# A change to a kernel

A Trainium2 kernel in raw Bass. Each change is traced through the code before it is run; then its result is given, and at the end why.

## The inputs

From the reference program:

~~~python
D_MODEL = 2048
BATCH = 1
SEQ = 256
DEPTH = 1
N_META = 16
CONV_W = D_MODEL // 2
N_CONV_GROUPS = 16
CONV_K = 3
RWKV_W = D_MODEL // 2
HEAD_N = 64
N_RWKV_HEADS = RWKV_W // HEAD_N
DECAY_LORA = 96
AAA_LORA = 96
GATE_LORA = 256
D_FF = 5632
FFN_K = 3
RMS_EPS = 1e-6
GN_EPS = 64e-5
DECAY_SCALE = math.exp(-0.5)
CONV_COLS = 3 * CONV_W
RWKV_COLS = 3 * RWKV_W + DECAY_LORA + AAA_LORA + GATE_LORA
IN_COLS = CONV_COLS + RWKV_COLS
N_MIXERS = 4
HEAD_DIM = 64
N_HEADS = D_MODEL // HEAD_DIM
N_KV_HEADS = N_HEADS // 4
GQA_GROUP = N_HEADS // N_KV_HEADS
WINDOW = 128
Q_BLOCK = 128
DIFF_HEADS = D_MODEL // (2 * HEAD_DIM)
DIFF_V_DIM = 2 * HEAD_DIM
HGRN_HEAD_DIM = 128
HGRN_HEADS = D_MODEL // HGRN_HEAD_DIM
HGRN_CHUNK = 64
IDX_HEADS = 16
IDX_DIM = 64
TOPK_MAX = 256
CONV_WIDTH = 3
NUM_BUCKETS = 32
MAX_DISTANCE = 128
N_SWA = len(range(0, DEPTH, N_MIXERS))
N_DIFF = len(range(1, DEPTH, N_MIXERS))
N_HGRN = len(range(2, DEPTH, N_MIXERS))
SWA_IN = sum(SWA_SPLITS)
def setup_inputs(seed=0):
    out = dict(first_inputs(seed))
    for name, value in second_inputs(seed + 1).items():
        if name != "x":
            out[name + "_2"] = value
    return out
def setup_inputs(seed=0):
    import zlib
    import numpy as np
    out = dict(_drawn_inputs(seed))
    spreads = {}
    factors = {'w_decay_up': 8.0, 'k_k': 7.489, 'ln_x_b': 3.223, 'swa_sinks_2': 5.346}
    for name, (base, spread) in spreads.items():
        noise = np.random.default_rng([zlib.crc32(name.encode()), seed]).standard_normal(out[name].shape)
        drawn = base * np.exp(spread * noise) if base else spread * noise
        out[name] = __import__('jax').numpy.asarray(drawn.astype(out[name].dtype))
    for name, factor in factors.items():
        out[name] = (out[name] * factor).astype(out[name].dtype)
    return out
~~~

## The kernel

This version passes the check below. Parts that the changes do not touch are left out, as marked.

~~~python
import math
from contextlib import ExitStack
import numpy as np
import concourse.bass as bass
from concourse import mybir
F32 = mybir.dt.float32
F32R = mybir.dt.float32r
ALU = mybir.AluOpType
ACT = mybir.ActivationFunctionType
P = 128
D = 2048
KT = D // P
SEQ = 256
N_META = 16
L = SEQ + N_META
# ... lines 16 to 18 left out
RT = RW // P
HEAD = 64
# ... lines 21 to 49 left out
C = 64
CHUNK_LENGTHS = [64, 64, 64, 64, 16]
LEVELS = [6, 6, 6, 6, 4]
SLOTS_OF = [["gram", "turn"] + [part + str(l) for l in range(1, LEVELS[c]) for part in "PJ"] + ["update", "output"]
# ... lines 54 to 81 left out
for _ab in WEAVE:
    _parts = []
    for _k in _ab:
        _parts.append(range(_n, _n + _k))
        _n += _k
    WEAVE_FILL.append(_parts)
    WEAVE_USED.append([[WEAVE_FIRST + x // 2 for x in part if x % 2] for part in _parts])
# ... lines 89 to 100 left out
def program(nc, d):
    with ExitStack() as ctx:
        def sem(name):
            return ctx.enter_context(nc.semaphore(name))
# ... lines 105 to 124 left out
        LENT = base[0] - 4 * L
# ... lines 126 to 144 left out
        pe1 = region("pe1", [P, RT, C + 1], 108032)
        pinv = region("pinv", [P, RT, C], 110112)
        fac = [region("fac0", [P, RT, 2, C], 112160), region("fac1", [P, RT, 2, C], 116256)]
        bk = region("bk", [P, RT, 2, C], 120352)
        lmask = region("lmask", [P, 6, C], 124448)
        gmask = region("gmask", [P, 2, C], 125984)
        identc = region("identc", [P, C], 126496)
# ... lines 152 to 154 left out
        kn = region("kn", [P, RT, L], 8704)
# ... lines 156 to 166 left out
        def chunk_buffer(name):
            t = region(name, [P, RT, C], _o[0])
            _o[0] += 4 * RT * C
            return t
        ga, gak, grb, grk = chunk_buffer("ga"), chunk_buffer("gak"), chunk_buffer("grb"), chunk_buffer("grk")
        am = [chunk_buffer("am0"), chunk_buffer("am1")]
        ub, vb, bt, kt = chunk_buffer("ub"), chunk_buffer("vb"), chunk_buffer("bt"), chunk_buffer("kt")
# ... lines 174 to 178 left out
        tt = at("tt", [P, RT, C], F32, LENT)
        tn = at("tn", [P, RT, C], F32, LENT + 4 * RT * C)
        qb = at("qb", [P, RT, C], F32, LENT + 8 * RT * C)
        zb = at("zb", [P, RT, C], F32, LENT + 12 * RT * C)
        st = region("st", [P, RT, C], 52224)
# ... lines 184 to 187 left out
        ysq = [region("ysq", [P, RT, C], 95200)] * 3 + [kt, bt]
# ... lines 189 to 202 left out
        vt = region("vt", [P, 2, 512], 76800)
        bias = region("bias", [P, N_HEADS, SEQ], 80896)
        yy = region("yy", [P, KT, 2, SEQ], 113664, F32R)
        y2h, y2l = yy[:, :, 0], yy[:, :, 1]
        SINKW = 2 * (QB + 1) + QB
        sc = region("sc", [P, 2, 2, SINKW], 146432)
        pr = region("pr", [P, 2, 2, SINKW], 152608)
        pt = region("pt", [P, 2, 6, QB], 158784)
        _o = [LENT + 16 * L]
        small = []
        for name, shape in (("sinks", [P, N_HEADS]), ("nsinks", [P, N_HEADS]), ("negmax", [P, 2, 2, 2]),
                            ("rowsum", [P, 2, 2, 2]), ("rdenom", [P, 2, 2, 2])):
            small.append(at(name, shape, F32, _o[0]))
            _o[0] += 4 * int(np.prod(shape[1:]))
        sinks, nsinks, negmax, rowsum, rdenom = small
        mix2 = region("mix2", [P, KT, SEQ], 52224)
        ps = ctx.enter_context(nc.psum_tensor("ps", [P, 8, 512], F32))
        landed = [sem(f"landed{i}") for i in range(RING)]
        high_ready, low_ready, chunk_used = sem("high_ready"), sem("low_ready"), sem("chunk_used")
        vec_landed, consts, h_again, lora_landed = sem("vec_landed"), sem("consts"), sem("h_again"), sem("lora_landed")
        h_landed = [sem(f"h_landed{i}") for i in range(8)]
        vec_rest, spare_ready = sem("vec_rest"), sem("spare_ready")
        bias_stored, bias_landed, erow_ready, sinks_landed = (sem("bias_stored"), sem("bias_landed"),
                                                              sem("erow_ready"), sem("sinks_landed"))
        bias_mm = sem("bias_mm")
        x_high, x_low, h_ready = sem("x_high"), sem("x_low"), sem("h_ready")
        sq_ready, sq_added = sem("sq_ready"), sem("sq_added")
        last_sq, gained, eps_ready = sem("last_sq"), sem("gained"), sem("eps_ready")
        column_ready, row_done, row_again = sem("column_ready"), sem("row_done"), sem("row_again")
        tile_done = sem("tile_done")
        ss_done, root_ready, rstd_ready = sem("ss_done"), sem("root_ready"), sem("rstd_ready")
        group_read = sem("group_read")
        cv_ready, sg_ready, av_ready, act_high, act_low = (sem("cv_ready"), sem("sg_ready"), sem("av_ready"),
                                                           sem("act_high"), sem("act_low"))
        dve_step, z_edge_zero = sem("dve_step"), sem("z_edge_zero")
        yv_ready, y_high, y_low = sem("yv_ready"), sem("y_high"), sem("y_low")
        z_ready = sem("z_ready")
# ... lines 240 to 245 stand in the diff
        kt_ready, vb_ready, bt_ready, tn_ready, tt_ready = (sem("kt_ready"), sem("vb_ready"), sem("bt_ready"),
                                                            sem("tn_ready"), sem("tt_ready"))
        am_ready, q_done, q_ready, dn_done, dt_done = (sem("am_ready"), sem("q_done"), sem("q_ready"), sem("dn_done"),
                                                       sem("dt_done"))
        z_done, zb_ready, u_done, u_ready, s_done, st_ready, y_done, y_ready = (
            sem("z_done"), sem("zb_ready"), sem("u_done"), sem("u_ready"), sem("s_done"), sem("st_ready"),
            sem("y_done"), sem("y_ready"))
        keys_ready, bonus_keys_ready, bonus_done, bonus_ready = (sem("keys_ready"), sem("bonus_keys_ready"),
                                                                 sem("bonus_done"), sem("bonus_ready"))
        centered, ysq_ready, spread_done, yroot_ready = (sem("centered"), sem("ysq_ready"), sem("spread_done"),
                                                         sem("yroot_ready"))
        yn_ready, yg_ready, gup_landed, taps_done = sem("yn_ready"), sem("yg_ready"), sem("gup_landed"), sem("taps_done")
        ups_ready = sem("ups_ready")
        v_turned, vt_ready, q_first = sem("v_turned"), sem("vt_ready"), sem("q_first")
        nsinks_ready, sink_ready, s_ready, sc_ready, p_ready, sum_ready, pn_ready = (
            sem("nsinks_ready"), sem("sink_ready"), sem("s_ready"), sem("sc_ready"), sem("p_ready"), sem("sum_ready"),
            sem("pn_ready"))
        p_turned, pt_ready, o_done, o_high, o_low = (sem("p_turned"), sem("pt_ready"), sem("o_done"),
                                                     sem("o_high"), sem("o_low"))
        G0, n = {}, 0
        for name, groups, _ in PROJECTIONS:
            G0[name] = n
            n += groups
        scratch = nc.dram_tensor("bias_rows", [N_HEADS, 384], F32, kind="Internal").ap()
        def vcol(name, i):
            return vec[:, bass.ds(VEC[name] + i, 1)]
        def over(ap, tiles):
            return ap.unsqueeze(1).broadcast_to([ap.shape[0], tiles, ap.shape[1]])
        SUMS = [("w_in", L), ("w_out", LG), ("gate_up", LG), ("down", SEQ),
                ("in2", SEQ), ("out2", SEQ), ("up2", SEQ), ("down2", SEQ)]
        SUM = {name: s for s, (name, _) in enumerate(SUMS)}
        TOKENS = dict(SUMS)
        OUTPUTS = ("w_out", "down", "out2", "down2")
        POST_GAIN = {"w_out": "g_post_mix", "down": "g_post_ffn", "out2": "norm1", "down2": "norm3"}
        WIDE = ("down", "out2", "down2")
        SQUARES = {name: KT - 2 if name in OUTPUTS else KT for name in SUM}
        SQ0 = {name: sum(SQUARES[x] for x, _ in SUMS[:s]) for name, s in SUM.items()}
# ... lines 283 to 295 left out
        N_RC = len(CHUNK_LENGTHS)
        T0 = [sum(CHUNK_LENGTHS[:c]) for c in range(N_RC)]
        LAST = N_RC - 1
        TA = T0[LAST - 1]
        TILE_HALF = [slice(0, 4), slice(4, 8)]
        def level(c, l):
            return sum(LEVELS[:c]) + l + 1
        def inner(c, l):
            return sum(LEVELS[:c]) - c + l
        def turned_level(c, l):
            return sum(LEVELS[:c]) - c + l + 1
        def not_last(c, l):
            return sum(LEVELS[:c]) - 2 * c + l
        def bank(b):
            return ps[:, b, :].rearrange("p (f t) -> p f t", f=RT)
        def grams(b):
            return ps[:, b:b + 2, :].rearrange("p b (f x t) -> p (b f) x t", f=4, x=2)
        HEAD_ROWS = [slice(0, HEAD), slice(HEAD, P)]
        block = ctx.enter_context(nc.Block())
        @block.sync
        def _(sp):
            def tiles_in(j):
                sp.dma_start(h[:, 2 * j:2 * j + 2, :], d["ht"][:, 2 * j:2 * j + 2, :]).then_inc(h_landed[j], 16)
            constants = [(ones, "ones", consts), (table, "table", consts), (onehot, "onehot", consts),
                         (maskrow, "maskrow", consts), (ident, "ident", consts), (bones, "bones", consts),
                         (aup, "aup", lora_landed), (wdu, "wdu", lora_landed), (reset, "reset", lora_landed),
                         (lmask, "lmask", lora_landed), (gmask, "gmask", lora_landed), (identc, "identc", lora_landed),
# ... lines 323 to 357 left out
        def _(pool):
# ... lines 359 to 365 left out
            for s, (name, n) in enumerate(SUMS):
# ... lines 367 to 391 left out
                for c, m in enumerate(CHUNK_LENGTHS):
# ... lines 393 to 395 left out
                    if c:
                        pool.wait_ge(b_turned, c)
                    if m < C:
                        pool.memset(bk[:], 0.0).then_inc(zeroed, 1)
                        pool.wait_ge(zeroed, 1)
                    pool.tensor_tensor(bk[:, :, 0, 0:m], b_[:, :, t0:t0 + m], pinv[:, :, 0:m], ALU.mult).then_inc(bk_ready, 1)
                    pool.wait_ge(bk_ready, 2 * c + 1)
                    pool.tensor_tensor(bk[:, :, 1, 0:m], z[:, 4:12, 1 + t0:1 + t0 + m], pinv[:, :, 0:m],
# ... lines 404 to 406 left out
        def _(act):
            def high(n, slot):
# ... lines 409 to 415 left out
                act.activation(wh[:, slot], raw[:, slot], ACT.Copy).then_inc(high_ready, 1)
# ... lines 417 to 427 left out
            def take_root(name):
                act.wait_ge(ss_done, SUM[name] + 1)
                if name in OUTPUTS:
# ... lines 431 to 437 left out
                    act.activation(rstd_post[:, 0:n], ps[:, 2, 0:n], ACT.Copy).then_inc(rstd_ready, 1)
# ... lines 439 to 442 left out
            def x_tile(name, k, t0, gain):
                n = TOKENS[name]
                act.activation(x_halves(name)[0][:, k, 0:n], h[:, k, t0:t0 + n], ACT.Copy, scale=vcol(gain, k)).then_inc(x_high, 1)
# ... lines 446 to 468 left out
            def mix_group(name, g, src, n):
# ... lines 470 to 481 left out
                if name in WIDE:
                    b = 4 * (g % 2)
                    act.wait_ge(chunk_used, FIRST[name] + (g + 1) * CHUNKS[name])
                    act.activation(second[:], ps[:, b:b + 4, SEQ:2 * SEQ], ACT.Copy).then_inc(second_ready, 1)
# ... lines 486 to 489 left out
                for k in range(4 * g, 4 * g + 4):
                    act.activation(src[:, k, :], src[:, k, :], ACT.Copy, scale=vcol(POST_GAIN[name], k)).then_inc(gained, 1)
            def kept(name):
                return min(FIRST[name] + 4 * CHUNKS[name] + RING - 1, N_CHUNKS)
            def plain(name, evacuate, skipped=0, stops={}, ahead=0, late=0):
                first, per = FIRST[name], CHUNKS[name]
                for g in range(skipped, GROUPS[name]):
# ... lines 497 to 505 left out
                    head = min(count, 1)
                    highs(start, head, start % RING)
                    if g and g - 1 not in stops:
                        evacuate(g - 1)
                    if count - head > 8:
                        more(start + head, count - head)
                    else:
                        highs(start + head, count - head, (start + head) % RING)
# ... lines 514 to 535 left out
            act.wait_ge(z_ready, 1)
# ... lines 537 to 561 left out
            act.activation(rkr[:], kn[:], ACT.Square).then_inc(pre_act, 1)
# ... lines 563 to 579 left out
            def refill(s):
                g = ENDED.get(s - 2)
                if g in (9, 12):
                    half = (g - 9) // 3
                    act.wait_ge(yv_ready, half + 1)
                    act.activation(ych[:, TILE_HALF[half]], bg[:], ACT.Copy).then_inc(y_high, 1)
                for n in USED[s]:
                    high(n + RING, n % RING)
            def squares_of_y(c):
                n, t0, b = CHUNK_LENGTHS[c], T0[c], bank(7)
                act.wait_ge(centered, c + 1)
                act.activation(ysq[c][:, :, 0:n], b[:, :, 0:n], ACT.Square)
                act.activation(kn[:, :, t0:t0 + n], b[:, :, 0:n], ACT.Copy).then_inc(ysq_ready, 1)
            def spread_of_y(c):
                n = CHUNK_LENGTHS[c]
                act.wait_ge(spread_done, c + 1)
                act.activation(ysq[c][:, :, 0:n], bank(7)[:, :, 0:n], ACT.Sqrt, scale=1.0 / HEAD,
                               bias=gn_eps[:, 0:1]).then_inc(yroot_ready, 1)
            def gates(half):
                act.wait_ge(pre_pe, 7 + half)
                act.wait_ge(bk_ready, 2 * N_RC)
                act.activation(gate[:, TILE_HALF[half]], ps[:, 0:4, 0:LG], ACT.Copy)
                for f in range(4 * half, 4 * half + 4):
                    last = act.activation(gatew[:, f], ps[:, f % 4, 0:LG], ACT.Copy, scale=vcol("ln_w", f))
                last.then_inc(pre_act, 1)
            for c in range(N_RC):
                n, t0 = CHUNK_LENGTHS[c], T0[c]
                refill(SLOT[c, "gram"])
                if c < LAST:
                    act.wait_ge(k_turned, c + 1)
                    act.activation(kt[:], bank(6), ACT.Copy).then_inc(kt_ready, 1)
                act.wait_ge(vb_turned, c + 1)
                act.activation(vb[:], bank(4), ACT.Copy).then_inc(vb_ready, 1)
                if c < LAST:
                    act.wait_ge(b_turned, c + 1)
                    act.activation(bt[:], bank(5), ACT.Copy).then_inc(bt_ready, 1)
                refill(SLOT[c, "turn"])
                for l in range(1, LEVELS[c]):
                    act.wait_ge(q_done, inner(c, l))
                    act.activation(qb[:], bank(4), ACT.Copy).then_inc(q_ready, 1)
                    if l == 1:
                        act.wait_ge(z_done, c + 1)
                        act.activation(zb[:], bank(7), ACT.Copy).then_inc(zb_ready, 1)
                    if l == 2 and c:
                        squares_of_y(c - 1)
                    if l == 3 and c:
                        spread_of_y(c - 1)
                    if l == 2 and c < LAST:
                        decays(c + 1)
                    if c == LAST and l >= 2:
                        gates(l - 2)
                    refill(SLOT[c, f"P{l}"])
                    refill(SLOT[c, f"J{l}"])
                act.wait_ge(u_done, c + 1)
# ... lines 634 to 640 stand in the diff
                    act.dma_start(gup[:], d["gup"]).then_inc(gup_landed, 16)
            act.wait_ge(yg_ready, 1)
            act.activation(yrh[:, :, 0:TA - TG], yg[:, :, 0:TA - TG], ACT.Copy).then_inc(y_high, 1)
            squares_of_y(LAST)
            refill(SLOT[LAST, "center"])
            spread_of_y(LAST)
            refill(SLOT[LAST, "var"])
            act.wait_ge(yg_ready, 2)
            act.activation(yrh[:, :, TA - TG:LG], yg[:, :, TA - TG:LG], ACT.Copy).then_inc(y_high, 1)
            act.dma_start(h[:], d["ht"]).then_inc(h_again, 16)
            plain("w_out", lambda g: mix_group("w_out", g, mix, LG), ahead=4, late=4)
            take_root("w_out")
            def residual_tile(name, k, t0, gain, base):
                act.wait_ge(h_ready, base + k + 1)
                x_tile(name, k, t0, gain)
            def feed_forward(name, block2):
                first = FIRST[name]
                P0 = PAIRS if block2 else 0
                def gated(p):
                    if not (isinstance(p, int) and p + P0 == 0):
                        act.wait_ge(av_ready, p + P0)
                    act.wait_ge(cv_ready, p + P0 + 1)
                    act.activation(sg[:], cv[:], ACT.Silu).then_inc(sg_ready, 1)
                def activated(p):
                    act.wait_ge(av_ready, p + P0 + 1)
                    act.activation(acth[:, bass.ds(p * 4, 4), :], av[:], ACT.Copy).then_inc(act_high, 1)
                def low_halves(p, half):
                    act.wait_ge(chunk_used, p * 16 + (first + 8 + 8 * half))
                    act.wait_ge(group_read, p * 2 + (G0[name] + half - 1))
                    act.wait_ge(rstd_ready, SUM[name] + 1)
                    act.activation(ups[half][:], ps[:, 4 * half:4 * half + 4, SEQ:2 * SEQ], ACT.Copy).then_inc(ups_ready, 1)
                def pair(p):
                    if block2:
                        highs(p * 16 + (first + 12), 1)
                        low_halves(p, 0)
                        highs(p * 16 + (first + 13), 2, 1)
                        gated(p)
# ... lines 678 to 705 left out
            act.activation(vt[:], ps[:, 6:8, :], ACT.Copy).then_inc(vt_ready, 1)
# ... lines 707 to 719 left out
            def turn_out(i):
# ... lines 721 to 723 left out
                act.activation(pt[:, i % 2].rearrange("p t q -> p (t q)"),
                               ps[:, 6:8, :].rearrange("p b n -> p (b n)")[:, 0:6 * QB], ACT.Copy).then_inc(pt_ready, 1)
            def out_high(i):
                act.wait_ge(o_done, i + 1)
                act.activation(y2h[:, i], ps[:, 7, SEQ:2 * SEQ], ACT.Copy).then_inc(o_high, 1)
# ... lines 729 to 749 left out
        def _(dve):
# ... lines 751 to 801 left out
            def plain(name, evacuate, skipped=0, stops={}, middles={}, ahead=0, late=0):
                first, per = FIRST[name], CHUNKS[name]
                for g in range(skipped, GROUPS[name]):
# ... lines 805 to 812 left out
                    head = min(count, 1)
                    lows(start, head, start % RING)
                    if g and g - 1 not in stops:
                        evacuate(g - 1)
                    if count - head > 8:
                        more(start + head, count - head)
                    elif g in middles:
                        lows(start + head, 3, (start + head) % RING)
                        middles[g]()
                        lows(start + head + 3, count - head - 3, (start + head + 3) % RING)
                    else:
                        lows(start + head, count - head, (start + head) % RING)
# ... lines 825 to 853 left out
            def z_shift(g):
                dve.wait_ge(group_read, g + 1)
                if g:
                    dve.wait_ge(z_ready, g)
# ... lines 858 to 863 left out
                last.then_inc(z_ready, 1)
            def keys():
                dve.wait_ge(z_ready, 3)
                for f in range(RT):
                    last = dve.tensor_scalar(kn[:, f], z[:, 4 + f, 1:L + 1], vcol("k_k", f), None, ALU.mult)
# ... lines 869 to 886 left out
            def inverse_lengths(c, half):
                n, t0 = CHUNK_LENGTHS[c], T0[c]
                part = rkr[:, TILE_HALF[half], t0:t0 + n]
                dve.wait_ge(pre_act, 9)
                dve.tensor_scalar(part, part, 1e-12, None, ALU.max).then_inc(dve_step, 1)
                dve.wait_ge(dve_step, steps.add())
                dve.reciprocal(part, part).then_inc(dve_step, 1)
                steps.add()
            def unit_keys(c):
                n, t0 = CHUNK_LENGTHS[c], T0[c]
                dve.wait_ge(dve_step, steps.n)
                dve.scalar_tensor_tensor(kn[:, :, t0:t0 + n], kn[:, :, t0:t0 + n], -1.0, rkr[:, :, t0:t0 + n], ALU.mult,
                                         ALU.mult).then_inc(dve_step, 1)
                dve.wait_ge(dve_step, steps.add())
                dve.scalar_tensor_tensor(b_[:, :, t0:t0 + n], kn[:, :, t0:t0 + n], -1.0, b_[:, :, t0:t0 + n], ALU.mult,
                                         ALU.mult).then_inc(keys_ready, 1)
            def factors(c):
# ... lines 904 to 907 left out
                if n < C:
                    dve.memset(dst[:, :, :, n:C], 0.0)
                dve.tensor_copy(pend[:, c], pe1[:, :, n])
                dve.tensor_tensor(dst[:, :, 0, 0:n], kn[:, :, t0:t0 + n], pe1[:, :, 0:n], ALU.mult)
# ... lines 912 to 954 left out
            def conv_read(s):
# ... lines 956 to 958 left out
                half, part = divmod(g - 7, 3)
                dve.wait_ge(chunk_used, 8 * (g + 1))
                if part == 2:
# ... lines 962 to 965 left out
                else:
                    if half:
                        dve.wait_ge(taps_done, half)
                    dve.tensor_tensor((hg if part else cg)[:], ps[:, 0:4, 0:LG + 2], over(rstd[:, TG - 2:L], 4),
                                      ALU.mult).then_inc(group_read, 1)
            def conv_rest(s):
                for age in range(4):
# ... lines 973 to 975 left out
                    half, part = divmod(g - 7, 3)
                    if part == 1 and age == 0:
# ... lines 978 to 980 left out
                    elif part == 1 and age == 1:
# ... lines 982 to 986 left out
                    elif part == 1:
# ... lines 988 to 998 left out
                    elif part == 2 and age == 0:
# ... lines 1000 to 1002 left out
                    elif part == 2 and age == 2:
# ... lines 1004 to 1012 left out
            def level_matrix(c, l):
                if l == 2:
                    dve.wait_ge(tt_ready, level(c, 0))
                dve.tensor_tensor(am[l % 2][:], ga[:], over(lmask[:, l], RT), ALU.mult).then_inc(am_ready, 1)
            def bonus_keys(c):
                now = slice(1 + T0[c], 1 + T0[c] + CHUNK_LENGTHS[c])
                zr = z[:, 12:20, now]
# ... lines 1020 to 1022 left out
                dve.tensor_tensor(zr, zr, z[:, 4:12, now], ALU.mult).then_inc(bonus_keys_ready, 1)
            def bonuses(c, b):
                n, now = CHUNK_LENGTHS[c], slice(1 + T0[c], 1 + T0[c] + CHUNK_LENGTHS[c])
                dve.wait_ge(bonus_done, c + 1)
                dve.tensor_tensor(z[:, 20:28, now], z[:, 20:28, now], bank(b)[:, :, 0:n], ALU.mult).then_inc(bonus_ready, 1)
            def inverse_spread(c, half):
                part = ysq[c][:, TILE_HALF[half], 0:CHUNK_LENGTHS[c]]
                dve.wait_ge(yroot_ready, c + 1)
                dve.reciprocal(part, part).then_inc(dve_step, 1)
                steps.add()
            def unit_y(c):
                n, t0 = CHUNK_LENGTHS[c], T0[c]
                dve.wait_ge(dve_step, steps.n)
                dve.tensor_tensor(kn[:, :, t0:t0 + n], kn[:, :, t0:t0 + n], ysq[c][:, :, 0:n], ALU.mult).then_inc(yn_ready, 1)
# ... lines 1037 to 1044 left out
            def gated(t0, t1, units):
                out = yg[:, :, t0 - TG:t1 - TG]
                dve.wait_ge(yn_ready, units)
                dve.tensor_tensor(out, kn[:, :, t0:t1], gatew[:, :, t0 - TG:t1 - TG], ALU.mult).then_inc(dve_step, 1)
                dve.wait_ge(dve_step, steps.add())
                dve.tensor_tensor(out, out, z[:, 20:28, 1 + t0:1 + t1], ALU.add).then_inc(yg_ready, 1)
            for c in range(N_RC):
# ... lines 1052 to 1056 left out
                dve.tensor_tensor(gak[:], grams(6)[:, :, 0], over(gmask[:, 0], RT), ALU.mult)
                dve.tensor_tensor(grk[:], grams(6)[:, :, 1], over(gmask[:, 1], RT), ALU.mult).then_inc(k_masked, 1)
                dve.wait_ge(gram_done, 2 * c + 2)
                dve.tensor_tensor(am[0][:], grams(4)[:, :, 0], over(lmask[:, 0], RT), ALU.mult).then_inc(am_ready, 1)
                dve.tensor_copy(ga[:], grams(4)[:, :, 0]).then_inc(dve_step, 1)
                ga_step = steps.add()
                dve.tensor_tensor(grb[:], grams(4)[:, :, 1], over(gmask[:, 1], RT), ALU.mult).then_inc(b_masked, 1)
                if c == 0:
                    z_shift(6)
                dve.wait_ge(am_ready, level(c, 0))
                dve.tensor_tensor(tt[:], am[0][:], over(identc[:], RT), ALU.add).then_inc(tt_ready, 1)
# ... lines 1068 to 1072 left out
                dve.wait_ge(am_turned, c + 1)
                dve.tensor_tensor(tn[:], bank(7), over(identc[:], RT), ALU.add).then_inc(tn_ready, 1)
                if c:
                    bonus_keys(c - 1)
                if c == LAST:
                    bonus_keys(c)
                refill(s)
                for l in range(1, LEVELS[c]):
# ... lines 1081 to 1084 left out
                    if l == 3 and c < LAST:
# ... lines 1086 to 1097 left out
                    if l < LEVELS[c] - 1:
                        dve.wait_ge(dn_done, not_last(c, l))
                        dve.wait_ge(tn_ready, turned_level(c, l - 1))
                        dve.tensor_tensor(tn[:], tn[:], bank(5), ALU.add).then_inc(tn_ready, 1)
                    dve.wait_ge(dt_done, inner(c, l))
                    dve.wait_ge(tt_ready, level(c, l - 1))
                    dve.tensor_tensor(tt[:], tt[:], bank(6), ALU.add).then_inc(tt_ready, 1)
                    if c and l == 3:
                        inverse_spread(c - 1, 0)
                    if 0 < c < LAST and l == 4:
# ... lines 1108 to 1113 left out
                if c == LAST:
# ... lines 1115 to 1121 left out
                if c < LAST:
                    dve.wait_ge(s_done, c + 1)
                    ends = pend[:, c].unsqueeze(2).broadcast_to([P, RT, C])
                    if c:
                        dve.wait_ge(st_ready, c)
                        dve.tensor_tensor(st[:], st[:], bank(5), ALU.add).then_inc(dve_step, 1)
                        dve.wait_ge(dve_step, steps.add())
                    dve.tensor_tensor(st[:], st[:] if c else bank(5), ends, ALU.mult).then_inc(st_ready, 1)
                else:
                    gated_bonus(TG, TA, LAST - 1)
                    gated(TG, TA, LAST - 1)
                refill(s)
            s = SLOT[LAST, "center"]
# ... lines 1135 to 1139 left out
            s = SLOT[LAST, "var"]
            gated_bonus(TA, L, N_RC)
            refill(s)
            inverse_spread(LAST, 0)
            inverse_spread(LAST, 1)
            unit_y(LAST)
# ... lines 1146 to 1310 left out
            def head(i, e):
                return 4 * (2 * (i // 4) + e) + i % 4
            def scores(i):
# ... lines 1314 to 1317 left out
                for e in range(2):
                    rev = bias[:, head(i, e), ::-1]
                    sink = nsinks[:, head(i, e):head(i, e) + 1]
# ... lines 1321 to 1375 left out
        def _(pe):
# ... lines 1377 to 1401 left out
            def chunks_of(name, n0, slot0, parity, moving, n, rows, before=None):
                per = CHUNKS[name]
                for c in rows:
                    pe.wait_ge(low_ready, n0 + (c - rows[0] + 1))
                    slot = (slot0 + c - rows[0]) % RING
# ... lines 1407 to 1482 left out
            def per_tile(b, half, lhs, rhs, n, parts=1):
                for i in range(4):
                    f = 4 * half + i
                    for k in range(parts):
                        last = pe.matmul(ps[:, b + i, 0:n], lhs(f, k), rhs(f, k), start=(k == 0), stop=(k == parts - 1))
                last.then_inc(pre_pe, 1)
            def head_lengths(half):
                for i in range(4):
                    for rows in HEAD_ROWS:
                        last = pe.matmul(ps[rows, 4 + i, 0:L], bones[rows, rows], rkr[rows, 4 * half + i, :], start=True, stop=True)
# ... lines 1493 to 1504 left out
            pe.wait_ge(z_ready, 1)
# ... lines 1506 to 1529 left out
            group("w_in", 5, 1, x_of(L), L)
            pe.wait_ge(group_read, 5)
            group("w_in", 6, 0, x_of(L), L)
            def x_conv(k):
                return xh[:, k, TG - 2:L], xl[:, k, TG - 2:L]
            def y_of(k):
                if k < RT:
                    return ych[:, k, :], ycl[:, k, :]
                return yrh[:, k - RT, :], yrl[:, k - RT, :]
            def fill(s):
                for x in FILL[s]:
                    n, kk = FIRST_FILL + x // 2, x % 2
                    if x < 96:
                        g, k = 7 + x // 16, x % 16
                        if k == 0:
                            pe.wait_ge(group_read, g)
                        (hi, lo), width = x_conv(k), LG + 2
                    else:
                        k = x - 96
                        if k == 0:
                            pe.wait_ge(pre_act, 11)
                            pe.wait_ge(y_low, 2)
                        (hi, lo), width = y_of(k), LG
                    if kk == 0:
                        pe.wait_ge(low_ready, n + 1)
                    for m in range(4):
                        out = ps[:, m, 0:width]
                        w_high, w_low = wh[:, n % RING, kk, m * P:(m + 1) * P], wl[:, n % RING, kk, m * P:(m + 1) * P]
                        pe.matmul(out, w_high, hi, start=(k == 0), stop=False)
                        pe.matmul(out, w_high, lo, start=False, stop=False)
                        last = pe.matmul(out, w_low, hi, start=False, stop=(x < 96 and k == KT - 1))
                    if kk:
                        last.then_inc(chunk_used, 1)
            def heads(b, terms, done, n=C, rows=C):
                for f in range(RT):
                    for x, (lhs, rhs) in enumerate(terms):
                        for e in range(2):
# ... lines 1567 to 1572 stand in the diff
                heads(4, [(lambda f: am[l % 2][:, f], lambda f: tn[:, f])], q_done)
            def join(c, l):
                pe.wait_ge(q_ready, inner(c, l))
                pe.wait_ge(tt_ready, level(c, l - 1))
                if l < LEVELS[c] - 1:
                    heads(5, [(lambda f: tt[:, f], lambda f: qb[:, f])], dn_done)
                heads(6, [(lambda f: qb[:, f], lambda f: tt[:, f])], dt_done)
            def over_heads(b, lhs, rhs, c, done):
                n = CHUNK_LENGTHS[c]
                for f in range(RT):
                    for rows in HEAD_ROWS:
                        last = pe.matmul(ps[rows, b, C * f:C * f + n], lhs[rows, rows], rhs(f)[rows], start=True, stop=True)
                last.then_inc(done, 1)
            def centers(c):
                pe.wait_ge(y_ready, c + 1)
                over_heads(7, center, lambda f: kn[:, f, T0[c]:T0[c] + CHUNK_LENGTHS[c]], c, centered)
            def spreads(c):
                pe.wait_ge(ysq_ready, c + 1)
                over_heads(7, bones, lambda f: ysq[c][:, f, 0:CHUNK_LENGTHS[c]], c, spread_done)
            def bonus_sums(c, b):
                pe.wait_ge(bonus_keys_ready, c + 1)
                over_heads(b, bones, lambda f: z[:, 12 + f, 1 + T0[c]:1 + T0[c] + CHUNK_LENGTHS[c]], c, bonus_done)
            def gates(half):
                pe.wait_ge(gup_landed, 16)
                if half:
                    pe.wait_ge(pre_act, 10)
                else:
                    pe.wait_ge(group_read, 13)
                per_tile(0, half, lambda f, k: gup[:, k, f * P:(f + 1) * P],
                         lambda f, k: z[:, 2 + k, 1 + TG:1 + L], LG, 2)
            def finish(c, name):
                if c and name == "J1":
                    pe.wait_ge(zb_ready, c + 1)
                    centers(c - 1)
                if c and name == "J2":
                    spreads(c - 1)
                if c and name == ("J4" if c < LAST else "J3"):
                    pe.wait_ge(yroot_ready, c)
                    bonus_sums(c - 1, 7)
                    if c == LAST:
                        bonus_sums(c, 5)
                if c == LAST and name in ("P2", "P3"):
                    gates(("P2", "P3").index(name))
                fill(SLOT[c, name])
            for c in range(N_RC):
                n, t0 = CHUNK_LENGTHS[c], T0[c]
                now = fac[c % 2]
                pe.wait_ge(fac_ready, c + 1)
                pe.wait_ge(bk_ready, 2 * c + 2)
                if c:
                    pe.wait_ge(tt_ready, level(c - 1, LEVELS[c - 1] - 1))
                    pe.wait_ge(u_ready, c)
                else:
                    pe.wait_ge(group_read, 6)
                for part in (1, 0):
# ... lines 1628 to 1662 stand in the diff
                        pe.wait_ge(bt_ready, c + 1)
                    join(c, l)
                    finish(c, f"J{l}")
                pe.wait_ge(tt_ready, level(c, LEVELS[c] - 1))
                pe.wait_ge(zb_ready, c + 1)
                if c:
                    pe.wait_ge(bonus_ready, c)
# ... lines 1670 to 1681 stand in the diff
            spreads(LAST)
            fill(SLOT[LAST, "var"])
            pe.wait_ge(yroot_ready, N_RC)
            pe.wait_ge(bonus_ready, N_RC)
            chunks_of("w_out", FIRST["w_out"] + 4, 0, 1, y_of, LG, range(0, 4))
            pe.wait_ge(y_low, 4)
            chunks_of("w_out", FIRST["w_out"] + 8, 0, 0, y_of, LG, range(4, 8))
            chunks_of("w_out", FIRST["w_out"] + 12, 0, 1, y_of, LG, range(4, 8))
            pe.wait_ge(group_read, G0["w_out"] + 1)
            group("w_out", 2, 0, y_of, LG)
            last_group("w_out", y_of, LG)
            square_sum("w_out")
            def feed_forward(name):
                n = TOKENS[name]
                r0 = G0[name]
                high, low = x_halves(name)
                def x_gate(k):
                    return high[:, k, 0:n], low[:, k, 0:n]
                def x_up(k):
                    return high[:, k, n - SEQ:n], low[:, k, n - SEQ:n]
                def x_both(k):
                    return x2[:, k], None
                open_two(name, (x_gate, x_up), (n, SEQ))
                first, second = (x_both, x_both) if name == "up2" else (x_gate, x_up)
                with pe.Fori(1, PAIRS) as p:
                    pe.wait_ge(group_read, 2 * p + (r0 - 1))
                    group(name, 2 * p, 0, first, n)
                    pe.wait_ge(group_read, 2 * p + r0)
                    group(name, 2 * p + 1, 1, second, SEQ)
            def down(name, p0):
                whole(name, lambda k: (act2[:, k], None), lambda k: (act2[:, k, 0], act2[:, k, 1]), SEQ,
                      lambda k: pe.wait_ge(act_low, p0 + k // 4 + 1))
            feed_forward("gate_up")
            down("down", 0)
            open_two("in2", (x_of(SEQ), x_of(SEQ)), (SEQ, SEQ))
            def in2_piece(g, c0, c1):
                n0 = FIRST["in2"] + 8 * g + c0
# ... lines 1719 to 1726 left out
            def fill_attention(part):
                for x in part:
# ... lines 1729 to 1752 left out
            def scores(i):
# ... lines 1754 to 1760 left out
                for b, (q0, cols) in enumerate(((0, slice(0, QB)), (QB, slice(QB, 384)))):
                    for e in range(2):
                        rows = HEAD_ROWS[e]
                        last = pe.matmul(ps[:, 4 + e, cols], qf[rows, i, q0:q0 + QB], kf[rows, g2, 0:QB + q0], start=True, stop=True)
# ... lines 1765 to 1777 left out
            def values(i):
                g2 = i // 4
                pe.wait_ge(pt_ready, i + 1)
                for b, terms in enumerate((((0, 0),), ((0, 1), (1, 2)))):
                    for x, (kb, t) in enumerate(terms):
                        for e in range(2):
                            last = pe.matmul(ps[HEAD_ROWS[e], 7, SEQ + QB * b:SEQ + QB * (b + 1)],
                                             vt[:, kb, P * g2 + 64 * e:P * g2 + 64 * e + 64], pt[:, i % 2, 3 * e + t, :],
                                             start=(x == 0), stop=(x == len(terms) - 1))
# ... lines 1787 to 1812 left out
def _chunks(w):
    rows, cols = w.shape
    w = w.reshape(rows // 256, 2, P, cols // 512, 512)
# ... lines 1816 to 1823 left out
def _constants():
    i = np.arange(P)
    same_head = (i[:, None] // C == i[None, :] // C).astype(np.float32)
    src, dst = i[:, None] % C, i[None, :] % C
    lsrc, ldst = i[:, None] % C, np.arange(C)[None, :]
    lmask = np.stack([(lsrc // (2 * m) == ldst // (2 * m)) * (lsrc % (2 * m) < m) * (ldst % (2 * m) >= m)
                      for m in (1, 2, 4, 8, 16, 32)], axis=1)
    t = np.arange(C)[None, :]
    gmask = np.stack([(i[:, None] % C) < t, (i[:, None] % C) <= t], axis=1)
    identc = lsrc == ldst
    center = np.eye(P) - same_head / HEAD
    reset = np.ones((P, L))
    reset[:, 0:L:C] = 0.0
# ... lines 1837 to 1843 left out
    return {"ident": np.eye(P), "ones": np.ones((P, P)), "bones": same_head, "lmask": lmask, "gmask": gmask,
            "identc": identc, "center": center, "reset": reset, "onehot": onehot, "maskrow": maskrow}
_OUT = (P, KT, SEQ)
def kernel(**inputs):
# ... lines 1848 to 1861 left out
    heads = a["swa_w_in_2"][0][:, :D].reshape(D, 4, 2, 4, HEAD).transpose(0, 1, 3, 2, 4).reshape(D, D)
    in2 = np.concatenate([a["swa_w_in_2"][0][:, D:], heads], axis=1)
# ... lines 1864 to 1892 left out
~~~

## The check

Each version is built for the chip and then run in the instruction-level simulator with its race detector on. The run must end, and the outputs must be finite and agree with the reference within bounds. A version can fail by a data race, a semaphore race, a deadlock, NaN or inf, wrong values, a read of memory that it has not written, or a refusal by the build. The simulator fills memory that was never written with NaN and refuses most reads of bytes that still belong to an earlier tile.

## Change 1, to the kernel above

~~~diff
--- before.py
+++ after.py
@@ -240,6 +240,8 @@
         stored, second_ready = sem("stored"), sem("second_ready")
         pre_act, pre_dve, pre_pe = sem("pre_act"), sem("pre_dve"), sem("pre_pe")
         exp_ready, fac_ready, bk_ready, zeroed = sem("exp_ready"), sem("fac_ready"), sem("bk_ready"), sem("zeroed")
+        kb_half, v_half, z_half, out_half, state_half = (sem("kb_half"), sem("v_half"), sem("z_half"), sem("out_half"),
+                                                         sem("state_half"))
         gram_done, k_masked, b_masked = sem("gram_done"), sem("k_masked"), sem("b_masked")
         k_turned, am_turned, vb_turned, b_turned = (sem("k_turned"), sem("am_turned"), sem("vb_turned"),
                                                     sem("b_turned"))
@@ -634,7 +636,11 @@
                 act.activation(ub[:], bank(7), ACT.Copy).then_inc(u_ready, 1)
                 refill(SLOT[c, "update"])
                 act.wait_ge(y_done, c + 1)
-                act.activation(kn[:, :, t0:t0 + n], bank(4)[:, :, 0:n], ACT.Copy).then_inc(y_ready, 1)
+                if c < LAST:
+                    act.activation(kn[:, :, t0:t0 + n], bank(4)[:, :, 0:n], ACT.Copy).then_inc(y_ready, 1)
+                else:
+                    act.activation(kn[:, 0:4, t0:t0 + n], bank(4)[:, 0:4, 0:n], ACT.Copy)
+                    act.activation(kn[:, 4:8, t0:t0 + n], bank(5)[:, 4:8, 0:n], ACT.Copy).then_inc(y_ready, 1)
                 refill(SLOT[c, "output"])
                 if c == LAST - 1:
                     act.wait_ge(taps_done, 2)
@@ -1567,6 +1573,12 @@
                             last = pe.matmul(ps[64 * e:64 * e + rows, b, C * f:C * f + n], lhs(f)[HEAD_ROWS[e]],
                                              rhs(f)[HEAD_ROWS[e]], start=(x == 0), stop=(x == len(terms) - 1))
                 last.then_inc(done, 1)
+            def head(b, f, lhs, rhs, crossed=False, start=True, stop=True, n=C, rows=C):
+                for e in range(2):
+                    o = 64 * (1 - e if crossed else e)
+                    last = pe.matmul(ps[o:o + rows, b, C * f:C * f + n], lhs[HEAD_ROWS[e]], rhs[HEAD_ROWS[e]], start=start,
+                                     stop=stop)
+                return last
             def product(c, l):
                 pe.wait_ge(am_ready, level(c, l))
                 pe.wait_ge(tn_ready, turned_level(c, l - 1))
@@ -1628,35 +1640,71 @@
                     if c and part == 0:
                         pe.wait_ge(y_ready, c)
                         pe.wait_ge(st_ready, c)
-                    for f in range(RT):
+                    for f in (0, 4, 1, 5, 2, 6, 3, 7):
                         for e in range(2):
-                            last = pe.matmul(ps[HEAD_ROWS[e], 4 + 2 * part + f // 4, P * (f % 4):P * (f % 4 + 1)],
+                            rows = HEAD_ROWS[1 - e if f >= 4 else e]
+                            last = pe.matmul(ps[rows, 4 + 2 * part + f // 4, P * (f % 4):P * (f % 4 + 1)],
                                              bk[HEAD_ROWS[e], f, part], now[HEAD_ROWS[e], f].rearrange("p x t -> p (x t)"),
                                              start=True, stop=True)
                     last.then_inc(gram_done, 1)
                 finish(c, "gram")
                 pe.wait_ge(k_masked, c + 1)
+                pe.wait_ge(b_masked, c + 1)
+                def turn_k(f):
+                    return head(6, f, bk[:, f, 1], identc, f >= 4)
+                def turn_b(f):
+                    return head(5, f, bk[:, f, 0], identc, f >= 4)
+                def turn_v(f):
+                    return head(4, f, z[:, 20 + f, 1 + t0:1 + t0 + n], identc, f >= 4, rows=n)
                 if c < LAST:
-                    heads(6, [(lambda f: bk[:, f, 1], lambda f: identc[:])], k_turned)
+                    for f in range(4):
+                        turn_k(f)
+                        last = turn_b(4 + f)
+                    last.then_inc(kb_half, 1)
                 pe.wait_ge(am_ready, level(c, 0))
-                heads(7, [(lambda f: am[0][:, f], lambda f: identc[:])], am_turned)
-                pe.wait_ge(b_masked, c + 1)
-                if c == 0:
-                    heads(5, [(lambda f: bk[:, f, 0], lambda f: identc[:])], b_turned)
-                    pe.wait_ge(z_ready, 7)
-                heads(4, [(lambda f: z[:, 20 + f, 1 + t0:1 + t0 + n], lambda f: identc[:])], vb_turned, rows=n)
-                if 0 < c < LAST:
-                    heads(5, [(lambda f: bk[:, f, 0], lambda f: identc[:])], b_turned)
+                pe.wait_ge(z_ready, 7)
+                for f in range(4):
+                    head(7, f, am[0][:, f], identc)
+                    last = turn_v(4 + f)
+                last.then_inc(v_half, 1)
+                for f in range(4, RT):
+                    last = head(7, f, am[0][:, f], identc)
+                last.then_inc(am_turned, 1)
+                if c < LAST:
+                    pe.wait_ge(kb_half, c + 1)
+                    for f in range(4):
+                        last_k = turn_k(4 + f)
+                        last = turn_b(f)
+                    last_k.then_inc(k_turned, 1)
+                    last.then_inc(b_turned, 1)
+                pe.wait_ge(v_half, c + 1)
+                for f in range(4):
+                    last = turn_v(f)
+                last.then_inc(vb_turned, 1)
                 finish(c, "turn")
                 for l in range(1, LEVELS[c]):
                     if l == 1:
                         pe.wait_ge(vb_ready, c + 1)
-                    product(c, l)
-                    if l == 1:
-                        terms = [(lambda f: gak[:, f], lambda f: vb[:, f])]
-                        if c:
-                            terms.append((lambda f: now[:, f, 0], lambda f: st[:, f]))
-                        heads(7, terms, z_done)
+                    if l == 1 and c:
+                        pe.wait_ge(am_ready, level(c, l))
+                        pe.wait_ge(tn_ready, turned_level(c, l - 1))
+                        for f in range(RT):
+                            last = head(4, f, am[l % 2][:, f], tn[:, f])
+                            if f < 4:
+                                z_last = head(7, 4 + f, now[:, 4 + f, 0], st[:, 4 + f], True, start=(f == 0), stop=False)
+                            if f == 3:
+                                z_last.then_inc(z_half, 1)
+                        last.then_inc(q_done, 1)
+                        pe.wait_ge(z_half, c)
+                        for f in range(RT):
+                            if f < 4:
+                                head(7, f, now[:, f, 0], st[:, f], start=False, stop=False)
+                            last = head(7, f, gak[:, f], vb[:, f], start=False, stop=(f == RT - 1))
+                        last.then_inc(z_done, 1)
+                    else:
+                        product(c, l)
+                        if l == 1:
+                            heads(7, [(lambda f: gak[:, f], lambda f: vb[:, f])], z_done)
                     finish(c, f"P{l}")
                     if l == 1 and c < LAST:
                         pe.wait_ge(kt_ready, c + 1)
@@ -1670,12 +1718,57 @@
                 heads(7, [(lambda f: tt[:, f], lambda f: zb[:, f])], u_done)
                 finish(c, "update")
                 pe.wait_ge(u_ready, c + 1)
-                terms = [(lambda f: vb[:, f], lambda f: grk[:, f, 0:n]), (lambda f: ub[:, f], lambda f: grb[:, f, 0:n])]
-                if c:
-                    terms.insert(0, (lambda f: st[:, f], lambda f: now[:, f, 1, 0:n]))
-                heads(4, terms, y_done, n=n)
-                if c < LAST:
-                    heads(5, [(lambda f: kt[:, f], lambda f: vb[:, f]), (lambda f: bt[:, f], lambda f: ub[:, f])], s_done)
+                def out_state(b, f, start):
+                    return head(b, f, st[:, f], now[:, f, 1, 0:n], start=start, stop=False, n=n)
+                def out_chunk(b, f, part, start=False, closing=False):
+                    lhs, rhs = ((vb, grk), (ub, grb))[part]
+                    return head(b, f, lhs[:, f], rhs[:, f, 0:n], f >= 4, start=start, stop=closing or (f == RT - 1 and part == 1), n=n)
+                def next_state(f, part, start=False):
+                    lhs, rhs = ((kt, vb), (bt, ub))[part]
+                    return head(5, f, lhs[:, f], rhs[:, f], f >= 4, start=start, stop=(f == 3 and part == 1))
+                if c == LAST:
+                    for f in range(4, RT):
+                        last = out_state(5, f, f == 4)
+                    last.then_inc(out_half, 1)
+                    for f in range(4):
+                        out_state(4, f, f == 0)
+                    for f in range(4):
+                        for part in range(2):
+                            out_chunk(4, f, part, closing=(f == 3 and part == 1))
+                    pe.wait_ge(out_half, c + 1)
+                    for f in range(4, RT):
+                        for part in range(2):
+                            last = out_chunk(5, f, part)
+                    last.then_inc(y_done, 1)
+                else:
+                    states = [(f, part) for f in range(4, RT) for part in range(2)]
+                    if c:
+                        for f in range(RT):
+                            out_state(4, f, f == 0)
+                            if f % 3 == 2:
+                                next_state(*states.pop(0), start=(f == 2))
+                    for f in range(4):
+                        for part in range(2):
+                            y_last = out_chunk(4, f, part, start=(c == 0 and f == 0 and part == 0))
+                            if 2 * f + part in (1, 4):
+                                next_state(*states.pop(0), start=(c == 0 and f == 0))
+                    y_last.then_inc(out_half, 1)
+                    for f, part in states:
+                        last = next_state(f, part)
+                    last.then_inc(state_half, 1)
+                    pe.wait_ge(out_half, c + 1)
+                    for f in (4, 5):
+                        for part in range(2):
+                            out_chunk(4, f, part)
+                    pe.wait_ge(state_half, c + 1)
+                    for f in range(4):
+                        for part in range(2):
+                            last = next_state(f, part)
+                            if f < 2:
+                                y_last = out_chunk(4, 6 + f, part)
+                        if f == 1:
+                            y_last.then_inc(y_done, 1)
+                    last.then_inc(s_done, 1)
                 finish(c, "output")
             centers(LAST)
             fill(SLOT[LAST, "center"])
~~~

### Trace

1. Hunks in order.
- Semaphores: adds `kb_half`, `v_half`, `z_half`, `out_half`, `state_half`.
- ScalarE: on the last chunk, y is read from bank 4 for f 0-3 and from bank 5 for f 4-7.
- `head(...)`: new per-f pair of matmuls. `crossed` sends row half e to output half 1-e.
- Grams: f order 0,4,1,5,…; f>=4 crossed (banks 5 and 7).
- Turns: k in bank 6, b in 5, v in 4, am in 7. f>=4 of k, b, v is crossed, and the order is changed.
- z for c>0: state terms and chunk terms in bank 7, the state terms of f 4-7 interleaved with q in bank 4.
- Output and state: bank 4 and bank 5 interleaved. On the last chunk bank 5 holds half of y.

2. Are head halves consistent? Grams for f>=4 put head e=0 on rows 64-127, so ga, gak, grb, grk, am, tt and tn are swapped there. `turn_v`, `turn_k` and `turn_b` cross f>=4, so vb, kt and bt are swapped as well. z's `now`·`st` term is natural and issued with `True` (crossed), which matches gak·vb. `out_chunk` and `next_state` cross swapped operands back to natural, matching uncrossed `out_state` and natural `st`. lmask, gmask and identc repeat every 64 rows. Values agree.

3. Do crossed and uncrossed writes meet in one bank? The Trainium skill's PSUM page says that two TensorE writes from different row tiles of one tiling mode into one bank × quadrant collide, so each switch here needs a completion wait or an explicit drain.
- Gram: bank 4+2·part is uncrossed, the next bank crossed.
- Turns: bank 6 takes f 0-3 uncrossed and bank 5 takes f 4-7 crossed; `kb_half >= c+1` then precedes the switch. Bank 4 takes f 4-7 crossed, then `v_half >= c+1`, then f 0-3. Bank 7 is uncrossed, and its crossed gram finished before `k_masked`.
- z: bank 7 crossed for 4-7, then `z_half >= c` (one increment per c>=1), then uncrossed. The earlier turn in bank 7 is closed by `tn_ready`.
- Output: bank 4 uncrossed until `out_half >= c+1`, then crossed; bank 5 crossed until `state_half >= c+1`, then uncrossed.
Every switch is behind a wait on an engine-attached increment.

4. Accumulation bits. For z, `start=(f == 0)` on f=4 covers both halves, as its two matmuls write rows 64-127 and 0-63. It clears bank 7's bits; later columns are overwritten first and then added to. Bank 4, c=1: `out_state` f=0 starts, and f 1-7 find clear bits. Bank 5: the first pop is at f=2 with start True, the second at f=5. The chunk loop pops at 2f+part = 1 and 4, leaving four of eight. For c=0 the first pop is at f=0, part 1, with start True. On the last chunk, f=4 starts bank 5 and f=0 starts bank 4. No group has its bits cleared midway.

5. Could the moved `z_ready >= 7` deadlock at c=0? VectorE issues `z_shift(6)` right after `b_masked`, before its `am_turned` wait, so nothing there depends on the turns PE now holds back.

6. Buffer reuse. Pool overwrites `bk` after `b_turned >= c`. That is on the last `turn_b`, issued after the last `turn_k`, and matmuls complete in program order per the Trainium skill's TensorE page. `y_done` comes at f=1 while bank 5 is still written; ScalarE reads only bank 4 then, and `s_done` is on the last state matmul.

7. Bank 5 on the last chunk now gets `out_state(5, f, f == 4)`. Before, `if c < LAST` kept the output phase out of bank 5 there. Who used it last? At J3 of LAST, `bonus_sums(c-1, 7)` and then `bonus_sums(c, 5)` write banks 7 and 5. VectorE reads them with `bonuses(c, b)`: `dve.tensor_tensor(..., bank(b)[:, :, 0:n], ...)`, then `bonus_ready` +1.

8. Count `bonus_ready`. There is one increment per bonus: chunks 0-2 during c=1-3, then chunk 3 (bank 7) and chunk 4 (bank 5) during LAST. Before u, PE waits `pe.wait_ge(bonus_ready, c)`, which is 4 at c=4 and guards bank 7. The fifth increment is the bank 5 read. Its only printed wait is `pe.wait_ge(bonus_ready, N_RC)`, after `spreads(LAST)` and so after the new writes.

9. Does another edge cover it? Between wait 4 and the bank 5 writes PE has `heads(7, … u_done)`, `finish(c, "update")` and `u_ready >= c+1`. `u_ready` comes from ScalarE, which waits only on `u_done`. `finish` may run `fill`, whose waits are `low_ready`, `group_read`, `pre_act` and `y_low`. `low_ready` comes from VectorE, but for chunks refilled a ring earlier. `tt_ready` at the last level is incremented inside the level loop, before the post-loop work. VectorE lines 1115 to 1121, the likely place of the two last bonuses, are left out, as are the fill tables. Their order is implied by the counted waits: chunk 3 before chunk 4, or the wait for 4 would not guard bank 7. No printed line orders the fifth read before the write.

10. Consequence. VectorE may still read bank 5 columns 64f to 64f+15 while PE writes columns 256 and up, at the same 16-wide offsets for f 4-7. This is both an overlap in bytes and a bank conflict. The u matmuls and ScalarE's copy leave time in practice, yet time is not an order, and the race detector looks for one.

11. ScalarE's new read of bank 5 follows `y_done`, put on the last `out_chunk(5, …)`. Later w_out writes follow `bonus_ready >= 5` and the centers' `y_ready`. Both are ordered.

12. Weighing. Layout, bits and row-tile switches hold. The one open place is the last chunk's reuse of bank 5 against VectorE's bonus read, guarded only for the fourth increment. A hidden edge through `fill` at "update" is the remaining way to a pass. The forecast is a data race on PSUM bank 5.

Verdict before the run: it fails with a data race (chance of passing: 27 in 100).

### Result

The version failed with a data race.

~~~text
PsumBankConflict: PSUM bank conflict (core 0): PE WRITE(ps) and the earlier DVE READ(ps) both use PSUM bank 5, partitions 0-31, and nothing orders them: the earlier instruction is DVE instruction #408 and engine PE is only synchronized with DVE instructions through #407.
Prior Instruction I-3937 : DVE TensorTensor wait:S[bonus_done]>=5 out=[dt.float32@z_set+5717:[[7644, 128], [273, 8], [1, 16]]] in=[dt.float32@z_set+5717:[[7644, 128], [273, 8], [1, 16]], dt.float32@ps_set+2560:[[4096, 128], [64, 8], [1, 16]]] op=AluOpType.mult  update:S[bonus_ready]++1
Current Instruction I-10985 :  PE Matmult wait:S[u_ready]>=5 out=[dt.float32@ps_set+2816:[[4096, 64], [1, 16]]] in=[dt.float32@fac0_set+576:[[1024, 64], [1, 16]], dt.float32@st_set+256:[[512, 64], [1, 64]]] start_tensor_calc=True stop_tensor_calc=False tile_size=(64, 64) tile_position=(0, 0) 
~~~

## Trying a fix

Steps 7 to 10 found it: DVE #408, `bonus_done>=5`, reads bank 5 from `ps` 2560 in 16-column runs; `out_state(5, 4, True)` writes from 2816, column 256. PE is synchronized through #407 only. `bonus_ready >= N_RC` must precede that write; step 9's hoped-for edge is absent.

~~~diff
--- before.py
+++ after.py
@@ -1728,4 +1728,5 @@
                     return head(5, f, lhs[:, f], rhs[:, f], f >= 4, start=start, stop=(f == 3 and part == 1))
                 if c == LAST:
+                    pe.wait_ge(bonus_ready, N_RC)
                     for f in range(4, RT):
                         last = out_state(5, f, f == 4)
~~~

The wait counts all five bonuses, so the bank 5 read is complete before its first overwrite. A deadlock is unlikely: the message shows the read waiting only for `bonus_done>=5`, which PE supplies at J3 of the last chunk. No count changes, and the later equal wait stays harmless. The remaining risk is a fault later in the last output phase or in the hand-over to `w_out`; the traced bits and row-tile switches there look sound. Chance of passing: 88 in 100.

The patched version passed the check.

The run confirms that with the wait the check finds no conflict on bank 5, no deadlock and no further fault; the patched version was not run on a chip. The patch cures the fault and keeps the whole change. It gives up any overlap of the last chunk's output matmuls in banks 4 and 5 with VectorE's final bonus read. VectorE's lines around the fifth bonus read are left out, so the absence of a deadlock is shown by the run and not by the printed code.

## Why change 1 failed

The rule that decides the case is in the message and on the Trainium skill's PSUM page: a VectorE read and a TensorE write in one bank and quadrant need an order. Before the change, `if c < LAST:` kept the output phase of the last chunk out of that bank. On overlap a chip raises PSUM_COLLISION and mostly returns wrong reads, so it is exposed; whether they overlap in time was not run.

The trace in hindsight. The forecast was right, and steps 7 to 9 decided it. One line of step 3 is too broad: its output bullet holds only for c < LAST. On the last chunk bank 4 stays uncrossed, and bank 5 is uncrossed until `out_half` and crossed after it, so that switch too is behind a wait.

Step 9 rested on the left-out fill tables and on VectorE lines not printed; the failing run settles that doubt, since no edge reaches the fifth bonus read. Step 10's "leave time in practice" is a guess, not run. The row-tile switches and accumulation bits of steps 3 and 4 drew no complaint in the patched version, which keeps those lines unchanged and adds only a wait.

To carry over. When a change gives a PSUM bank a new use, find the last access by each other engine to that bank in the same quadrants, read or write, and check that some edge orders that very access before the new use; where the edge is a counted wait on increments of that engine's own compute instructions, its count must include that access or a later compute instruction of that engine, and not only the one before it.
